# A change to a kernel

A Trainium2 kernel in raw Bass. Each change is traced through the code before it is run; then its result is given, and at the end why.

## The inputs

From the reference program:

~~~python
D_MODEL = 1024
BATCH = 1
SEQ = 1024
DEPTH = 1
DEC_BATCH = 8
DEC_SEQ = 1
PAST_LEN = 1024
PAGE_SIZE = 128
CHUNK = 128
A_GROUPS = 8
A_GROUP_DIM = 64
A_WIDTH = A_GROUPS * A_GROUP_DIM
HEAD_DIM = 64
HEADS_PER_GROUP = 4
DILATION_GROUPS = ((128, 1), (512, 4), (2048, 16))
N_DGROUPS = len(DILATION_GROUPS)
B_QK_WIDTH = N_DGROUPS * HEADS_PER_GROUP * HEAD_DIM
B_OUT_WIDTH = HEADS_PER_GROUP * HEAD_DIM
ROPE_THETA = 10000.0
IN_SPLITS = (A_WIDTH, 2 * A_WIDTH, 2 * A_WIDTH + B_QK_WIDTH, 2 * A_WIDTH + 2 * B_QK_WIDTH,
             2 * A_WIDTH + 3 * B_QK_WIDTH, 2 * A_WIDTH + 3 * B_QK_WIDTH + D_MODEL)
IN_WIDTH = 2 * A_WIDTH + 3 * B_QK_WIDTH + 2 * D_MODEL
N_EXPERT_GROUPS = 4
EXPERTS_PER_GROUP = 8
N_EXPERTS = N_EXPERT_GROUPS * EXPERTS_PER_GROUP
TOP_K = 2
D_EXPERT = 512
MOE_BLOCK = 128
EPS = 1e-6
kernel_name = 'gated_gmlp_dilated_swa_hiermoe_step'
~~~

The reference program's inputs, by name, type and shape:

~~~text
x_prompt: float32 [1, 1024, 1024]
x_sample: float32 [8, 1, 1024]
cache_kv_g0: float32 [1, 8, 128, 2, 4, 64]
cache_kv_g1: float32 [1, 8, 512, 2, 4, 64]
cache_kv_g2: float32 [1, 8, 1024, 2, 4, 64]
norm1_g: float32 [1, 1024]
w_in: float32 [1, 1024, 5376]
b_in: float32 [1, 5376]
a_ln_g: float32 [1, 512]
a_ln_b: float32 [1, 512]
w_spatial: float32 [1, 8, 128, 128]
b_spatial: float32 [1, 8, 128]
w_a_proj: float32 [1, 512, 1024]
w_b_proj: float32 [1, 256, 1024]
w_o: float32 [1, 1024, 1024]
norm2_g: float32 [1, 1024]
w_group_router: float32 [1, 1024, 4]
b_group_router: float32 [1, 4]
w_expert_router: float32 [1, 1024, 32]
b_expert_router: float32 [1, 32]
w_gate: float32 [1, 32, 1024, 512]
w_up: float32 [1, 32, 1024, 512]
w_down: float32 [1, 32, 512, 1024]
final_norm_g: float32 [1024]
~~~

## The kernel

This version passes the check below. Parts that the changes do not touch are left out, as marked.

~~~python
from contextlib import ExitStack
import numpy as np
import concourse.bass as bass
from concourse import mybir
from concourse.alu_op_type import AluOpType as ALU
ACT = mybir.ActivationFunctionType
F32 = mybir.dt.float32
F32R = mybir.dt.float32r
I32 = mybir.dt.int32
X = mybir.AxisListType.X
P = 128
D = 1024
KD = D // P
SEQ = 1024
NS = 8
TOK = SEQ + NS
NT = SEQ // P
TILES = NT + 1
# ... lines 19 to 25 left out
H = 4
DH = 64
HW = H * DH
# ... lines 29 to 31 left out
NE = 32
# ... lines 33 to 35 left out
BLK = 128
NBMAX = (2 * TOK + NE * (BLK - 1)) // BLK
CW = 256
AR = HW + 2 * H
COL_U, COL_VA, COL_Q, COL_K, COL_V = 0, AW, 2 * AW, 2 * AW + NG * HW, 2 * AW + 2 * NG * HW
# ... lines 41 to 67 left out
def rows(t):
    return P if t < NT else NS
# ... lines 70 to 88 left out
def build(nc, a, out):
    ctx = ExitStack()
    with ctx:
        front = []
        def sem(name):
            front.append(nc.alloc_semaphore(name))
            return front[-1]
        def sem_b(name):
            return ctx.enter_context(nc.semaphore(name))
# ... lines 98 to 109 left out
        class Region:
            def __init__(self, at, end=top):
                self.at, self.end = at, end
            def __call__(self, name, shape, dt=F32):
                size = int(np.prod(shape[1:])) * 4
                t = nc.alloc_sbuf_tensor_at(name, shape, dt, offset=self.at)
                self.at += (size + 31) // 32 * 32
                assert self.at <= self.end, (name, self.at, self.end)
                return t
# ... lines 119 to 123 left out
        blk_e = keep("block_expert", [1, NBMAX + 1], I32)
        nblk = keep("n_blocks", [1, 2], I32)
        bcol = keep("bias_columns", [P, ZW // P])
        eps = keep("epsilon", [P, 1])
        mv = keep("va_moments", [P, TILES, 2])
        ss = keep("square_sums", [P, TILES])
        rstd = keep("rstd", [P, TILES])
        hh_at = keep.at
        r0 = Region(hh_at)
        hh = r0("h_T_hi", [P, KD, TOK], F32R)
        hl = r0("h_T_lo", [P, KD, TOK], F32R)
        raw_at = r0.at
        raw = r0("w_raw", [P, 2, KD, CW])
        wh = r0("w_hi", [P, 2, KD, CW], F32R)
        wl = r0("w_lo", [P, 2, KD, CW], F32R)
        r1_at = r0.at
# ... lines 140 to 154 left out
        kv_p = [out[2 + g].rearrange("l b s two h e -> (l b s) two (h e)") for g in range(NG)]
        kv_s = [out[5 + g].rearrange("l b s two h e -> (l b s) two (h e)") for g in range(NG)]
# ... lines 157 to 162 stand in the diff
        kT = r1("k_T", [P, 2, SEQ])
        vg = r1("v_group", [P, NT, HW])
        cs = r1("cos_sin", [P, TILES, 2 * DH])
        brow = r1("bias_row", [P, 2, CW])
        prob = r1("prob", [P, H, 2 * P])
        probT = r1("prob_T", [P, 2 * H, P])
        rec = r1("record", [P, 4, AR])
        mask = r1("mask_band", [P, 2 * P])
        mask2 = r1("mask_residues", [P, P])
# ... lines 172 to 184 stand in the diff
        s_bcol = sem("bias_columns_ready")
        s_eps = sem("epsilon_set")
        s_sq = sem("squares_summed")
        s_hn = sem("h_normed")
        s_hT = sem("h_transposed")
        s_hh = sem("h_hi_ready")
        s_hl = sem("h_lo_ready")
# ... lines 192 to 194 left out
        s_wh = sem("w_hi_ready")
        s_wl = sem("w_lo_ready")
# ... lines 197 to 246 left out
        with nc.Block() as block:
            @block.sync
            def _(sp):
                def load_x(t):
                    if t >= 3:
                        sp.wait_ge(s_hT, t - 2)
                    sp.dma_start(xin[0:rows(t), t % 3, :], x_rows[t]).then_inc(s_x[t % 3], 16)
                def load_chunk(c):
                    kind, _, col = CHUNKS[c]
                    if c >= 2:
                        sp.wait_ge(s_wl, c - 1)
                    sp.dma_start(raw[:, c % 2], w_in_v[:, :, col:col + CW]).then_inc(s_w[c % 2], 16)
# ... lines 259 to 263 left out
                sp.dma_start(ident[:], a["c_ident"]).then_inc(s_const, 16)
                sp.dma_start(g1row[:], a["norm1_g"][0].partition_broadcast(P)).then_inc(s_const, 16)
# ... lines 266 to 276 stand in the diff
                sp.dma_start(mask[:], a["c_mask"]).then_inc(s_const, 16)
                sp.dma_start(mask2[:], a["c_mask2"]).then_inc(s_const, 16)
                def store_rows(i):
                    c, t, _ = STEPS[i]
                    kind, g, _ = CHUNKS[c]
                    if kind in "qk":
                        if stores(i):
# ... lines 284 to 299 left out
                def store_record(n):
                    g, j = ATT[n]
                    sp.wait_ge(s_rec, n + 1)
# ... lines 303 to 308 stand in the diff
                            g = CHUNKS[c][1]
                            if g:
# ... lines 311 to 321 left out
                    sp.wait_ge(s_recd[s], 16 * rec_stored(max(n for n in range(len(ATT)) if n % 4 == s)))
                sp.wait_ge(s_vo, 16 * v_stored(NG - 1))
# ... lines 324 to 330 stand in the diff
                    slot = RPOS[i] % 3
                    pool.wait_ge(s_z, DPOS[i] + 1)
# ... lines 333 to 337 left out
                    t0 = ropet[0:r, 0, :].rearrange("p (h e) -> p h e", h=H)
                    t1 = ropet[0:r, 1, :].rearrange("p (h e) -> p h e", h=H)
                    pool.tensor_tensor(t0, z, cosb, ALU.mult).then_inc(s_pool, 1)
                    pool.tensor_tensor(t1[:, :, 0:32], z[:, :, 32:DH], sin_lo, ALU.mult).then_inc(s_pool, 1)
                    pool.tensor_tensor(t1[:, :, 32:DH], z[:, :, 0:32], sin_hi, ALU.mult).then_inc(s_pool, 1)
# ... lines 343 to 349 left out
                    pool.tensor_tensor(rot[0:r, slot, :], ropet[0:r, 0, :], ropet[0:r, 1, :], ALU.add) \
# ... lines 351 to 353 left out
            def _(act):
                def h_hi(t):
                    r = rows(t)
                    act.wait_ge(s_hT, t + 1)
                    for half in range(2):
                        src = bank(3 + 2 * (t % 2) + half).rearrange("p (k q) -> p k q", k=4)[:, :, 0:r]
                        nc.scalar.copy(hh[:, 4 * half:4 * half + 4, t * P:t * P + r], src).then_inc(s_hh, 1)
                act.wait_ge(s_const, 16 * 3)
# ... lines 362 to 378 stand in the diff
                        act.wait_ge(s_pj, FIRST_STEP[c - 1])
# ... lines 380 to 387 stand in the diff
                        c, n, j = STEPS[i]
# ... lines 389 to 391 left out
                        nc.scalar.activation(uT[:, f, j * TC:(j + 1) * TC], bank(i % 2)[:, 0:TC],
                                             ACT.Gelu_apprx_tanh,
                                             bias=bcol[:, COL_U // P + f:COL_U // P + f + 1]).then_inc(s_fm, 1)
# ... lines 395 to 405 left out
                    if i in AT_STEP:
# ... lines 407 to 410 left out
                        for h in range(H):
                            e = nc.scalar.activation(prob[:, h, k0:2 * P], prob[:, h, k0:2 * P], ACT.Exp,
                                                     bias=rec[:, b % 4, HW + h:HW + h + 1],
                                                     accum_out=rec[:, b % 4, HW + H + h:HW + H + h + 1])
                        e.then_inc(s_ex, 1)
                    if i >= 1 and i - 1 < NSTEP and CHUNKS[STEPS[i - 1][0]][0] == "va":
                        c, t, _ = STEPS[i - 1]
                        half = va[0:rows(t), t, CHUNKS[c][1] * CW:(CHUNKS[c][1] + 1) * CW]
# ... lines 419 to 421 left out
            def _(dve):
                link = chain_of(dve, s_dve)
# ... lines 424 to 429 stand in the diff
                        dve.wait_ge(s_hh, 2 * t + half + 1)
                        src = bank(3 + 2 * (t % 2) + half).rearrange("p (k q) -> p k q", k=4)[:, :, 0:r]
                        cols = slice(t * P, t * P + r)
# ... lines 433 to 456 stand in the diff
                        c, t, _ = STEPS[i]
                        kind, g, _ = CHUNKS[c]
                        r = rows(t)
# ... lines 460 to 472 left out
                        else:
# ... lines 474 to 477 left out
                                dve.wait_ge(s_ro[RPOS[i] % 3], 16 * ring_stored(RPOS[old]))
# ... lines 479 to 484 stand in the diff
                        nc.vector.tensor_copy(rec[:, b % 4, 0:HW], bank(7)[:, 0:HW]).then_inc(s_rec, 1)
# ... lines 486 to 491 left out
                    if i in AT_STEP:
                        b = AT_STEP[i]
                        g, j = ATT[b]
                        k0 = 0 if has_prev(g, j) else P
                        m = (mask2[:, :] if g == 2 else mask[:, k0:2 * P]).unsqueeze(1)
                        dve.wait_ge(s_sc, b + 1)
                        if b == 0:
                            dve.wait_ge(s_const, 16 * 5)
                        if b:
                            dve.wait_ge(s_pT, b)
                        if b >= 4:
                            dve.wait_ge(s_recd[b % 4], 16 * rec_stored(b - 4))
                        for pair in range(2):
                            src = bank(3 + pair).rearrange("p (h k) -> p h k", h=2)[:, :, k0:2 * P]
                            nc.vector.scalar_tensor_tensor(
                                prob[:, pair:H:2, k0:2 * P], src, SCALE,
                                m.to_broadcast([P, 2, 2 * P - k0]), ALU.mult, ALU.add).then_inc(s_sb, 1)
                        dve.wait_ge(s_sb, 2 * b + 2)
                        nc.vector.tensor_reduce(rec[:, b % 4, HW:HW + H], prob[:, :, k0:2 * P], X, ALU.max,
                                                negate=True).then_inc(s_nm, 1)
                    if i >= 2 and i - 2 < NSTEP and CHUNKS[STEPS[i - 2][0]][:2] == ("va", 1):
                        t = STEPS[i - 2][1]
                        r = rows(t)
# ... lines 515 to 518 left out
                        dve.wait_ge(s_ln, t + 1)
            @block.tensor
# ... lines 521 to 527 stand in the diff
                        pe.wait_ge(s_hl, 2 * (t - 1))
                    for k in range(KD):
# ... lines 530 to 540 stand in the diff
                    if i >= 2:
                        wait_evicted(pe, i - 2)
                    for k in range(KD):
                        H_, L_ = wh[:, c % 2, k], wl[:, c % 2, k]
# ... lines 545 to 549 left out
                        else:
                            dst = bank(i % 2)[0:rows(t), 0:CW]
# ... lines 552 to 556 left out
                                                 stop=(k == KD - 1 and n == 2))
                    m.then_inc(s_pj, 1)
# ... lines 559 to 564 stand in the diff
                        if n:
                            pe.wait_ge(s_qk, n)
# ... lines 567 to 639 left out
        def split_hi_chunk(act, c):
            act.wait_ge(s_w[c % 2], 16 * (c // 2 + 1))
            nc.scalar.activation(wh[:, c % 2].rearrange("p k n -> p (k n)"),
                                 raw[:, c % 2].rearrange("p k n -> p (k n)"), ACT.Copy).then_inc(s_wh, 1)
        def split_lo_chunk(dve, c):
            dve.wait_ge(s_wh, c + 1)
            nc.vector.tensor_tensor(wl[:, c % 2].rearrange("p k n -> p (k n)"),
                                    raw[:, c % 2].rearrange("p k n -> p (k n)"),
                                    wh[:, c % 2].rearrange("p k n -> p (k n)").bitcast(F32),
                                    ALU.subtract).then_inc(s_wl, 1)
        with nc.Block() as block:
            @block.sync
            def _(sp):
# ... lines 653 to 664 left out
                for c in range(NC1, NC1 + 2):
                    col = CHUNKS[c][2]
                    sp.dma_start(raw[:, c % 2], w_in_v[:, :, col:col + CW]).then_inc(s_w[c % 2], 16)
# ... lines 668 to 671 left out
            def _(pool):
                pool.wait_ge(s_mc, 16 * 8)
                for t in range(TILES):
                    r = rows(t)
                    pool.wait_ge(s_nv, t + 1)
                    pool.tensor_tensor(va[0:r, t, :], va[0:r, t, :], lng[0:r, :], ALU.mult).then_inc(s_pool, 1)
                    pool.wait_ge(s_pool, 3 * len(ROTATED) + t + 1)
                    pool.tensor_tensor(va[0:r, t, :], va[0:r, t, :], lnb[0:r, :], ALU.add).then_inc(s_vn, 1)
            @block.scalar
            def _(act):
                nc.scalar.activation(mv[:, 0:NT, 1], mv[:, 0:NT, 1], ACT.Sqrt, bias=eps[:]).then_inc(s_sd, 1)
                nc.scalar.activation(mv[0:NS, NT, 1:2], mv[0:NS, NT, 1:2], ACT.Sqrt,
                                     bias=eps[0:NS, :]).then_inc(s_sd, 1)
# ... lines 685 to 692 left out
            def _(dve):
# ... lines 694 to 698 left out
                for t in range(TILES):
                    r = rows(t)
                    nc.vector.tensor_scalar(va[0:r, t, :], va[0:r, t, :], mv[0:r, t, 0:1], mv[0:r, t, 1:2],
                                            ALU.subtract, ALU.mult).then_inc(s_nv, 1)
                dve.wait_ge(s_mc, 16 * 8)
                for half in range(2):
                    dve.wait_ge(s_wsT, half + 1)
                    nc.vector.tensor_tensor(wsT[:, 4 * half:4 * half + 4, :],
                                            bank(6 + half).rearrange("p (g t) -> p g t", g=4),
                                            causal[:].unsqueeze(1).to_broadcast([P, 4, P]),
                                            ALU.mult).then_inc(s_wsm, 1)
                split_lo_chunk(dve, NC1)
                split_lo_chunk(dve, NC1 + 1)
                for t in range(TILES):
# ... lines 713 to 716 left out
                    if t == NT:
# ... lines 718 to 722 left out
                        nc.vector.tensor_tensor(v8, v8, b00[:].unsqueeze(2).to_broadcast([NS, 8, 64]),
                                                ALU.add).then_inc(s_smix, 1)
                        dve.wait_ge(s_mx, TILES)
                        nc.vector.tensor_tensor(sa4, ps4, uT[:, :, cols], ALU.mult).then_inc(s_sa, 1)
                    else:
# ... lines 728 to 731 left out
                        nc.vector.tensor_tensor(sa4, sa4, uT[:, :, cols], ALU.mult).then_inc(s_sa, 1)
                    dve.wait_ge(s_sah, t + 1)
                    nc.vector.tensor_tensor(sal[:, :, cols], sa4, sah[:, :, cols].bitcast(F32),
                                            ALU.subtract).then_inc(s_sal, 1)
# ... lines 736 to 798 left out
        with nc.Block() as block:
# ... lines 800 to 838 left out
            def _(act):
                def group_exp(g):
                    nk = CACHED[g]
                    act.wait_ge(s_snm, g + 1)
                    nc.scalar.activation(prs[:, 0:nk], prs[:, 0:nk], ACT.Exp, bias=sst[:, g, 0:1],
                                         accum_out=sst[:, g, 1:2]).then_inc(s_sex, 1)
# ... lines 845 to 866 left out
            def _(dve):
                link = chain_of(dve, s_cd)
                def group_scores(g):
# ... lines 870 to 875 left out
                    nc.vector.tensor_reduce(ssc[0:nk, :],
                                            kc[0:nk, :, 0:HW].rearrange("p b (h e) -> p b h e", h=H),
                                            X, ALU.add).then_inc(s_ss, 1)
# ... lines 879 to 889 left out
                def combine(t):
# ... lines 891 to 914 left out
                    nc.vector.tensor_tensor(nrm[0:r, 0:n], lo.unsqueeze(1).to_broadcast([r, n, H]), nm,
                                            ALU.subtract).then_inc(s_cdf, 1)
# ... lines 917 to 930 left out
                    else:
                        link(red)
                        vs = new[:].rearrange("p (g w) c -> p g w c", g=NG)
                        for g in range(NG):
# ... lines 935 to 937 left out
                            add = nc.vector.tensor_tensor(ocm[0:NS, :], ocm[0:NS, :], vs[:, g, 2, :], ALU.add)
                            if g < NG - 1:
                                link(add)
                        add.then_inc(s_oc, 1)
                for t in range(TILES + 1):
# ... lines 943 to 947 left out
                    if t:
# ... lines 949 to 951 left out
                        nc.vector.tensor_tensor(ol_[:, :, cols], bank(6)[:, 0:2 * r].rearrange("p (a q) -> p a q", a=2),
                                                oh_[:, :, cols].bitcast(F32), ALU.subtract).then_inc(s_ol, 1)
# ... lines 954 to 1007 left out
        with nc.Block() as block:
            @block.sync
            def _(sp):
# ... lines 1011 to 1022 left out
                sp.dma_start(ys_d[FULL * BLK:].rearrange("(b p) c -> p b c", p=P),
                             zero[:].unsqueeze(1).to_broadcast([P, NBMAX - FULL, D])).then_inc(s_zf, 16)
                for u in range(NU):
                    if u + 1 < NU:
                        load_unit(u + 1)
                    if u + 2 < NU:
                        c = NC1 + u + 2
                        sp.wait_ge(s_wl, c - 1)
# ... lines 1031 to 1044 left out
            def _(act):
# ... lines 1046 to 1051 left out
                for s, (u, n, j) in enumerate(GS):
# ... lines 1053 to 1062 left out
                    nc.scalar.activation(sig[:, s % 2], bank(s % 2)[:, 0:TC], ACT.Sigmoid,
                                         bias=bcol[:, f:f + 1]).then_inc(s_sg, 1)
            @block.vector
            def _(dve):
                def unit_lo(u):
                    dve.wait_ge(s_abh, u + 1)
                    nc.vector.tensor_tensor(abl[:, u % 2, 0:proj_k(u)], abr[:, 0:proj_k(u)],
                                            abh[:, u % 2, 0:proj_k(u)].bitcast(F32), ALU.subtract).then_inc(s_abl, 1)
                unit_lo(0)
                nm = 0
                for s, (u, n, j) in enumerate(GS):
# ... lines 1074 to 1086 left out
                    else:
# ... lines 1088 to 1092 left out
                        nc.vector.tensor_tensor(dst, dst, prd[:, nm % 2], ALU.add).then_inc(s_mg, 1)
                        nm += 1
            @block.tensor
            def _(pe):
                for s, (u, n, j) in enumerate(GS):
                    c = NC1 + u
                    tok, col = slice(j * TC, (j + 1) * TC), slice(n * P, (n + 1) * P)
                    pe.wait_ge(s_wl, c + 1)
# ... lines 1101 to 1126 left out
        x2 = r5("x_mixed", [P, 2, D])
        h2 = r5("moe_rows", [P, 2, D])
        h2T = r5("moe_T", [P, 2, KD, P])
        jk5 = r5("square_junk2", [P, D])
# ... lines 1131 to 1143 left out
        s_x2 = sem_b("x_mixed_ready")
        s_x2o = [sem_b(f"x_mixed_stored{i}") for i in range(2)]
        s_sq5 = sem_b("squares2_summed")
# ... lines 1147 to 1154 left out
        with nc.Block() as block:
            @block.sync
            def _(sp):
                wo_v = a["w_o"][0].rearrange("(k p) n -> p k n", p=P)
                def load_wo(c):
                    if c >= 2:
                        sp.wait_ge(s_wol, c - 1)
                    sp.dma_start(raw[:, c % 2], wo_v[:, :, c * CW:(c + 1) * CW]).then_inc(s_wo[c % 2], 16)
                def load_tile(t):
                    r = rows(t)
                    if t >= 2:
                        sp.wait_ge(s_mtl, t - 1)
                        sp.wait_ge(s_x2, 2 * (t - 1))
# ... lines 1168 to 1185 left out
                for t in range(TILES):
                    r = rows(t)
                    if t + 2 < TILES:
                        load_tile(t + 2)
                    sp.wait_ge(s_x2, 2 * (t + 1))
                    sp.dma_start(x2_d[t * P:t * P + r], x2[0:r, t % 2, :]).then_inc(s_x2o[t % 2], 16)
# ... lines 1192 to 1198 left out
            def _(act):
                def tile_hi(t):
                    r = rows(t)
# ... lines 1202 to 1205 left out
                def wo_hi(c):
                    act.wait_ge(s_wo[c % 2], 16 * (c // 2 + 1))
                    nc.scalar.copy(woh[:, :, c * CW:(c + 1) * CW], raw[:, c % 2]).then_inc(s_woh, 1)
# ... lines 1209 to 1213 left out
                for t in range(TILES + 1):
                    if t + 1 < TILES:
# ... lines 1216 to 1224 stand in the diff
                    if t:
                        r = rows(t - 1)
# ... lines 1227 to 1232 left out
            def _(dve):
                link = chain_of(dve, s_c5)
                def tile_lo(t):
                    r = rows(t)
                    dve.wait_ge(s_mth, t + 1)
                    nc.vector.tensor_tensor(mtl[:, t % 2, :, 0:r], mtr[:, t % 2, :, 0:r],
                                            mth[:, t % 2, :, 0:r].bitcast(F32), ALU.subtract).then_inc(s_mtl, 1)
                def wo_lo(c):
                    dve.wait_ge(s_woh, c + 1)
                    nc.vector.tensor_tensor(wol[:, :, c * CW:(c + 1) * CW], raw[:, c % 2],
                                            woh[:, :, c * CW:(c + 1) * CW].bitcast(F32),
                                            ALU.subtract).then_inc(s_wol, 1)
# ... lines 1245 to 1249 left out
                for t in range(TILES + 1):
                    if t + 1 < TILES:
                        tile_lo(t + 1)
                    if t < TILES:
                        r = rows(t)
# ... lines 1255 to 1257 left out
                            dve.wait_ge(s_x2o[t % 2], 16 * (t // 2))
                        for half in range(2):
# ... lines 1260 to 1265 stand in the diff
                            dve.wait_ge(s_rc, 16 * 6)
                        if t >= 2:
                            dve.wait_ge(s_h2o[t % 2], 16 * (t // 2))
                            dve.wait_ge(s_h2T, t - 1)
                        nc.vector.scalar_tensor_tensor(h2[0:r, t % 2, :], x2[0:r, t % 2, :], rstd[0:r, t:t + 1],
                                                       g2row[0:r, :], ALU.mult, ALU.mult).then_inc(s_h2, 1)
                    if t:
                        r = rows(t - 1)
                        dve.wait_ge(s_rt, t)
                        nc.vector.tensor_tensor(logits[0:r, t - 1, :], bank(6)[0:r, 0:36], brr[0:r, :],
                                                ALU.add).then_inc(s_lg, 1)
            @block.tensor
            def _(pe):
                for t in range(TILES + 1):
                    if t < TILES:
                        r = rows(t)
                        pe.wait_ge(s_mtl, t + 1)
                        if t >= 2:
                            pe.wait_ge(s_x2, 2 * (t - 1))
# ... lines 1285 to 1294 left out
                    if t:
                        r = rows(t - 1)
# ... lines 1297 to 1349 left out
        with nc.Block() as block:
# ... lines 1351 to 1364 left out
            def _(dve):
# ... lines 1366 to 1380 left out
                V.tensor_tensor(ge[:], gl, col(gmx[:], 4), ALU.subtract).then_inc(s_ge, 1)
# ... lines 1382 to 1391 left out
                V.tensor_tensor(v12[:, 1], v12[:, 1], v12[:, 0], ALU.subtract).then_inc(s_vd, 1)
                link(V.tensor_tensor(msk[:], oh1[:], oh2[:], ALU.add))
                V.tensor_tensor(msk[:], msk[:], col(valid[:]), ALU.mult).then_inc(s_mk, 1)
# ... lines 1395 to 1454 left out
        UN = 6
# ... lines 1456 to 1459 left out
        xg = r7("block_rows", [P, D])
# ... lines 1461 to 1466 left out
        yb = r7("block_out", [P, D])
        s_ui = [sem_b(f"expert_half_in{u}") for u in range(UN)]
# ... lines 1469 to 1483 left out
        def over_blocks(eng, body, n):
            body(0)
            body(1)
            with eng.Fori(2, NBMAX) as b:
                with eng.If(b < n):
                    body(b)
        def later(b, d):
            return not isinstance(b, int) or b >= d
        with nc.Block() as block:
# ... lines 1493 to 1511 stand in the diff
                landed = pool.alloc_register("tokens_landed")
                tab_v = tab_d.rearrange("(b p) o -> b p o", p=P)
                def body(b):
                    if later(b, 1):
                        pool.wait_ge(s_xg, 16 * b)
                    pool.dma_start(idx[:], tab_v[bass.ds(b, 1)].rearrange("b p o -> (b p) o")).then_inc(s_ix, 16)
                    pool.reg_mov(landed, 16 * b + 16)
                    pool.wait_ge(s_ix, 16)
                    pool.wait_ge(s_ix, landed)
                    if later(b, 1):
                        pool.wait_ge(s_xT, b)
                    pool.indirect_dma_start(xg[:], None, h2_d[:, :],
                                            bass.IndirectOffsetOnAxis(ap=idx[:, 0:1], axis=0)).then_inc(s_xg, 16)
                over_blocks(pool, body, n)
            @block.scalar
            def _(act):
                n = act.value_load(nblk[0:1, 0:1], min_val=2 * TOK // BLK, max_val=NBMAX)
                last2 = act.value_load(nblk[0:1, 1:2], min_val=2 * TOK // BLK - 2, max_val=NBMAX - 2)
                def split_hi(m, b):
                    for u in (2 * m, 2 * m + 1):
                        act.wait_ge(s_ui[u], 16 * b + 16)
                        if later(b, 1):
                            act.wait_ge(s_um[m], 2 * b - 1 + u % 2)
                        nc.scalar.copy(weh[:, u], wraw[:, u]).then_inc(s_uh[m], 1)
                def silu(b):
                    act.wait_ge(s_um[0], 2 * b + 2)
                    if later(b, 1):
# ... lines 1539 to 1557 left out
                def body(b):
                    split_hi(0, b)
                    if later(b, 1):
                        silu(b - 1)
                    rows_hi(b)
                    split_hi(1, b)
                    if later(b, 2):
                        out_rows(b - 2)
                    if later(b, 1):
                        hidden_hi(b - 1)
                        split_hi(2, b - 1)
# ... lines 1569 to 1579 left out
            def _(dve):
                n = dve.value_load(nblk[0:1, 0:1], min_val=2 * TOK // BLK, max_val=NBMAX)
                last2 = dve.value_load(nblk[0:1, 1:2], min_val=2 * TOK // BLK - 2, max_val=NBMAX - 2)
                def split_lo(m, b):
                    for u in (2 * m, 2 * m + 1):
                        dve.wait_ge(s_uh[m], 2 * b + 1 + u % 2)
                        nc.vector.tensor_tensor(wel[:, u], wraw[:, u], weh[:, u].bitcast(F32),
                                                ALU.subtract).then_inc(s_ul[m], 1)
                def hidden(b):
# ... lines 1589 to 1592 left out
                    nc.vector.tensor_tensor(hid[:], bank(1), sil[:], ALU.mult).then_inc(s_hd, 1)
                def rows_lo(b):
                    for half in range(2):
                        dve.wait_ge(s_xh, 2 * b + half + 1)
                        nc.vector.tensor_tensor(
                            xTl[:, 4 * half:4 * half + 4].rearrange("p k q -> p (k q)"), bank(2 + half),
                            xTh[:, 4 * half:4 * half + 4].rearrange("p k q -> p (k q)").bitcast(F32),
                            ALU.subtract).then_inc(s_xl, 1)
                def hidden_lo(b):
                    dve.wait_ge(s_th, b + 1)
                    nc.vector.tensor_tensor(hTl[:].rearrange("p k q -> p (k q)"), bank(4),
                                            hTh[:].rearrange("p k q -> p (k q)").bitcast(F32),
                                            ALU.subtract).then_inc(s_tl, 1)
                def body(b):
                    split_lo(0, b)
                    if later(b, 1):
                        hidden(b - 1)
                    rows_lo(b)
                    split_lo(1, b)
                    if later(b, 1):
                        hidden_lo(b - 1)
                        split_lo(2, b - 1)
# ... lines 1615 to 1619 left out
            def _(pe):
                n = pe.value_load(nblk[0:1, 0:1], min_val=2 * TOK // BLK, max_val=NBMAX)
                last2 = pe.value_load(nblk[0:1, 1:2], min_val=2 * TOK // BLK - 2, max_val=NBMAX - 2)
# ... lines 1623 to 1668 left out
                def body(b):
                    rows_T(b)
                    if later(b, 2):
                        down(b - 2)
                    if later(b, 1):
                        hidden_T(b - 1)
                    gate_up(0, b)
                    gate_up(1, b)
                over_blocks(pe, body, n)
                down(last2)
                hidden_T(last2 + 1)
                down(last2 + 1)
        r8 = Region(hh_at)
        y1 = r8("first_rows", [P, 2, D])
        y2 = r8("second_rows", [P, 2, D])
        xf = r8("x_rows_final", [P, 2, D])
        yo = r8("y_out", [P, 2, D])
        jk8 = r8("square_junk3", [P, D])
        gfr = r8("final_norm_row", [P, D])
        s_gf = sem_b("final_gain_in")
        s_yi = [sem_b(f"expert_rows_in{i}") for i in range(2)]
        s_xf = [sem_b(f"x_final_in{i}") for i in range(2)]
        s_f1 = sem_b("first_added")
        s_f2 = sem_b("second_added")
        s_sq8 = sem_b("squares3_summed")
        s_r8 = sem_b("scale3_ready")
        s_fo = sem_b("y_ready")
        s_out = [sem_b(f"y_stored{i}") for i in range(2)]
        y_rows = [out[0][0, t * P:(t + 1) * P] for t in range(NT)] + [out[1].rearrange("b s d -> (b s) d")]
        with nc.Block() as block:
            @block.sync
            def _(sp):
                sp.dma_start(gfr[:], a["final_norm_g"].partition_broadcast(P)).then_inc(s_gf, 16)
                for t in range(TILES + 1):
                    if t < TILES:
                        r = rows(t)
# ... lines 1705 to 1707 left out
                    if t:
                        r = rows(t - 1)
# ... lines 1710 to 1714 left out
            def _(pool):
                for t in range(TILES):
                    r = rows(t)
                    for k, y in enumerate((y1, y2)):
                        if t >= 2:
                            pool.wait_ge(s_f2 if k else s_fo, t - 1)
                        pool.indirect_dma_start(y[0:r, t % 2, :], None, ys_d[:, :],
                                                bass.IndirectOffsetOnAxis(ap=dest[0:r, t, k:k + 1], axis=0)) \
                            .then_inc(s_yi[t % 2], 16)
            @block.scalar
# ... lines 1725 to 1733 stand in the diff
            @block.vector
            def _(dve):
                dve.wait_ge(s_gf, 16)
                for t in range(TILES + 1):
                    if t < TILES:
                        r = rows(t)
                        dve.wait_ge(s_yi[t % 2], 32 * (t // 2 + 1))
                        dve.wait_ge(s_xf[t % 2], 16 * (t // 2 + 1))
                        nc.vector.scalar_tensor_tensor(y1[0:r, t % 2, :], y1[0:r, t % 2, :], gate2[0:r, t, 0:1],
                                                       xf[0:r, t % 2, :], ALU.mult, ALU.add).then_inc(s_f1, 1)
# ... lines 1744 to 1749 stand in the diff
                        dve.wait_ge(s_sq8, 2 * t)
                        nc.vector.reciprocal(rstd[0:r, t - 1:t], ss[0:r, t - 1:t]).then_inc(s_r8, 1)
                        dve.wait_ge(s_r8, t)
                        if t >= 3:
                            dve.wait_ge(s_out[p], 16 * ((t - 1) // 2))
                        nc.vector.scalar_tensor_tensor(yo[0:r, p, :], y1[0:r, p, :], rstd[0:r, t - 1:t],
                                                       gfr[0:r, :], ALU.mult, ALU.mult).then_inc(s_fo, 1)
# ... lines 1757 to 1760 left out
_OUTS = [(1, SEQ, D), (NS, 1, D)] + [(1, 1, KEEP[g], 2, H, DH) for g in range(NG)] + \
        [(1, NS, 1, 2, H, DH)] * NG + [(1, NS, 1, AW)]
def _constants():
# ... lines 1764 to 1767 left out
    c["c_mask"] = np.where(band, f(0), f(NEG)).astype(f)
    c["c_mask2"] = np.where(((q - k) % 2 == 0) & (k <= q), f(0), f(NEG)).astype(f)
# ... lines 1770 to 1782 left out
    c["c_ramp"] = np.concatenate([NEG_GROUPS - np.arange(NEG_GROUPS), NE - np.arange(NE),
                                  np.arange(NBMAX + 1), BLK * np.arange(TILES)]).astype(f)
# ... lines 1785 to 1801 left out
~~~

## The check

Each version is built for the chip and then run in the instruction-level simulator with its race detector on. The run must end, and the outputs must be finite and agree with the reference within bounds. A version can fail by a data race, a semaphore race, a deadlock, NaN or inf, wrong values, a read of memory that it has not written, or a refusal by the build. The simulator fills memory that was never written with NaN and refuses most reads of bytes that still belong to an earlier tile.

## Change 1, to the kernel above

~~~diff
--- before.py
+++ after.py
@@ -157,6 +157,7 @@
         v_chunk = out[8].rearrange("l b s c -> (l b s) c")
         r1 = Region(r1_at)
         va = r1("va", [P, TILES, AW])
+        u_at = r1.at
         uT = r1("u_T", [P, 4, TOK])
         r1b_at = r1.at
         qT = r1("q_T", [P, 2, SEQ])
@@ -172,13 +173,13 @@
         lnst = r1("ln_stats", [P, 16])
         zr = r1("z_rows", [P, 2, HW])
         rot = r1("rotated", [P, 3, HW])
-        rx = Region(r1b_at)
+        ropet = r1("rope_term", [P, 2, HW])
+        rx = Region(u_at, r1b_at)
         xin = rx("x_in", [P, 3, D])
+        g1row = rx("norm1_row", [P, D])
+        rx = Region(r1_at, u_at)
         junk = rx("square_junk", [P, D])
-        g1row = rx("norm1_row", [P, D])
         brows = rx("bias_rows", [ZW // P, P])
-        rl = Region(r1.at)
-        ropet = rl("rope_term", [P, 2, HW])
         s_const = sem("const_in")
         s_x = [sem(f"x_in{i}") for i in range(3)]
         s_bT = sem("bias_transposed")
@@ -266,11 +267,8 @@
                 for t in range(3):
                     load_x(t)
                 sp.dma_start(brows[:], a["b_in"][0].rearrange("(j p) -> j p", p=P)).then_inc(s_const, 16)
-                for t in range(3, TILES):
-                    load_x(t)
                 sp.dma_start(raw[:, 0], w_in_v[:, :, CHUNKS[0][2]:CHUNKS[0][2] + CW]).then_inc(s_w[0], 16)
                 sp.dma_start(raw[:, 1], w_in_v[:, :, CHUNKS[1][2]:CHUNKS[1][2] + CW]).then_inc(s_w[1], 16)
-                sp.wait_ge(s_hT, TILES)
                 for c in range(2):
                     sp.dma_start(brow[:, c], a["b_in"][0, CHUNKS[c][2]:CHUNKS[c][2] + CW].partition_broadcast(P)) \
                       .then_inc(s_b[c], 16)
@@ -303,6 +301,8 @@
                     sp.dma_start(perm_rows(att_d[g, 0:SEQ], g, j), rec[:, n % 4, :]) \
                       .then_inc(s_recd[n % 4], 16)
                 for i in range(NSTEP + 3):
+                    if i + 3 < TILES:
+                        load_x(i + 3)
                     c = STEPS[i][0] if i < NSTEP else None
                     if i < NSTEP and i == FIRST_STEP[c]:
                         if CHUNKS[c][0] == "q":
@@ -324,7 +324,6 @@
             @block.gpsimd
             def _(pool):
                 link = chain_of(pool, s_pool)
-                pool.wait_ge(s_hT, TILES)
                 for i in ROTATED:
                     c, t, _ = STEPS[i]
                     g, r, n = CHUNKS[c][1], rows(STEPS[i][1]), ROTPOS[i]
@@ -362,17 +361,6 @@
                 act.wait_ge(s_eps, 2)
                 act.wait_ge(s_bT, 1)
                 nc.scalar.copy(bcol[:], bank(0)[:, 0:ZW // P]).then_inc(s_bcol, 1)
-                for t in range(TILES):
-                    r = rows(t)
-                    act.wait_ge(s_x[t % 3], 16 * (t // 3 + 1))
-                    nc.scalar.activation(junk[0:r, :], xin[0:r, t % 3, :], ACT.Square,
-                                         accum_out=ss[0:r, t:t + 1]).then_inc(s_sq, 1)
-                    if t:
-                        h_hi(t - 1)
-                    act.wait_ge(s_sq, 2 * t + 1)
-                    nc.scalar.activation(ss[0:r, t:t + 1], ss[0:r, t:t + 1], ACT.Sqrt, scale=1.0 / D,
-                                         bias=eps[0:r, :]).then_inc(s_sq, 1)
-                h_hi(TILES - 1)
                 def split_hi(c):
                     act.wait_ge(s_w[c % 2], 16 * (c // 2 + 1))
                     if c >= 2:
@@ -380,8 +368,20 @@
                     nc.scalar.activation(wh[:, c % 2].rearrange("p k n -> p (k n)"),
                                          raw[:, c % 2].rearrange("p k n -> p (k n)"),
                                          ACT.Copy).then_inc(s_wh, 1)
+                def norm_root(t):
+                    r = rows(t)
+                    act.wait_ge(s_sq, 2 * t + 1)
+                    nc.scalar.activation(ss[0:r, t:t + 1], ss[0:r, t:t + 1], ACT.Sqrt, scale=1.0 / D,
+                                         bias=eps[0:r, :]).then_inc(s_sq, 1)
+                norm_root(0)
+                norm_root(1)
+                h_hi(0)
                 split_hi(0)
+                h_hi(1)
                 for i in range(NSTEP + 3):
+                    if i + 2 < TILES:
+                        norm_root(i + 2)
+                        h_hi(i + 2)
                     if i < NSTEP and STEPS[i][0] + 1 < NC1 and i == FIRST_STEP[STEPS[i][0]] + 1:
                         split_hi(STEPS[i][0] + 1)
                     if i < NSTEP and CHUNKS[STEPS[i][0]][0] == "u":
@@ -424,6 +424,12 @@
                 nc.vector.memset(eps[:], EPS).then_inc(s_eps, 1)
                 nc.vector.memset(logits[:, NT, :], 0.0).then_inc(s_eps, 1)
                 dve.wait_ge(s_const, 16 * 3)
+                def split_lo(c):
+                    dve.wait_ge(s_wh, c + 1)
+                    nc.vector.tensor_tensor(wl[:, c % 2].rearrange("p k n -> p (k n)"),
+                                            raw[:, c % 2].rearrange("p k n -> p (k n)"),
+                                            wh[:, c % 2].rearrange("p k n -> p (k n)").bitcast(F32),
+                                            ALU.subtract).then_inc(s_wl, 1)
                 def h_lo(t):
                     r = rows(t)
                     for half in range(2):
@@ -433,24 +439,26 @@
                         ks = slice(4 * half, 4 * half + 4)
                         nc.vector.tensor_tensor(hl[:, ks, cols], src, hh[:, ks, cols].bitcast(F32),
                                                 ALU.subtract).then_inc(s_hl, 1)
-                for t in range(TILES):
+                def norm_rows(t):
                     r = rows(t)
+                    xr = xin[0:r, t % 3, :]
+                    dve.wait_ge(s_x[t % 3], 16 * (t // 3 + 1))
+                    if t:
+                        dve.wait_ge(s_sq, 2 * t)
+                    nc.vector.tensor_tensor_reduce(junk[0:r, :], xr, xr, 1.0, 0.0, ALU.mult, ALU.add,
+                                                   ss[0:r, t:t + 1]).then_inc(s_sq, 1)
                     dve.wait_ge(s_sq, 2 * (t + 1))
                     rs = rstd[0:r, t:t + 1]
                     link(nc.vector.reciprocal(rs, ss[0:r, t:t + 1]))
-                    nc.vector.scalar_tensor_tensor(xin[0:r, t % 3, :], xin[0:r, t % 3, :], rs, g1row[0:r, :],
-                                                   ALU.mult, ALU.mult).then_inc(s_hn, 1)
-                    if t:
-                        h_lo(t - 1)
-                h_lo(TILES - 1)
-                def split_lo(c):
-                    dve.wait_ge(s_wh, c + 1)
-                    nc.vector.tensor_tensor(wl[:, c % 2].rearrange("p k n -> p (k n)"),
-                                            raw[:, c % 2].rearrange("p k n -> p (k n)"),
-                                            wh[:, c % 2].rearrange("p k n -> p (k n)").bitcast(F32),
-                                            ALU.subtract).then_inc(s_wl, 1)
+                    nc.vector.scalar_tensor_tensor(xr, xr, rs, g1row[0:r, :], ALU.mult, ALU.mult).then_inc(s_hn, 1)
+                norm_rows(0)
+                norm_rows(1)
+                h_lo(0)
                 split_lo(0)
+                h_lo(1)
                 for i in range(NSTEP + 3):
+                    if i + 2 < TILES:
+                        norm_rows(i + 2)
                     if i < NSTEP and STEPS[i][0] + 1 < NC1 and i == FIRST_STEP[STEPS[i][0]] + 1:
                         split_lo(STEPS[i][0] + 1)
                     if i in DPOS:
@@ -479,6 +487,8 @@
                             dst = rot[0:r, RPOS[i] % 3, :]
                         nc.vector.tensor_tensor(dst, bank(i % 2)[0:r, 0:CW], brow[0:r, c % 2, :],
                                                 ALU.add).then_inc(s_z, 1)
+                    if i + 2 < TILES:
+                        h_lo(i + 2)
                     if i >= 2 and i - 2 in AT_STEP:
                         b = AT_STEP[i - 2]
                         dve.wait_ge(s_pv, b + 1)
@@ -521,7 +531,7 @@
             def _(pe):
                 pe.wait_ge(s_const, 16 * 3)
                 nc.tensor.transpose(bank(0)[:, 0:ZW // P], brows[:], ident[0:ZW // P, 0:ZW // P]).then_inc(s_bT, 1)
-                for t in range(TILES):
+                def norm_T(t):
                     r = rows(t)
                     pe.wait_ge(s_hn, t + 1)
                     if t >= 2:
@@ -530,11 +540,14 @@
                         dst = bank(3 + 2 * (t % 2) + k // 4)[:, (k % 4) * P:(k % 4) * P + r]
                         m = nc.tensor.transpose(dst, xin[0:r, t % 3, k * P:(k + 1) * P], ident[0:r, 0:r])
                     m.then_inc(s_hT, 1)
+                norm_T(0)
+                norm_T(1)
                 def project(i):
                     c, t, j = STEPS[i]
                     kind, g, _ = CHUNKS[c]
+                    if i < TILES:
+                        pe.wait_ge(s_hl, 2 * (i + 1))
                     if i == 0:
-                        pe.wait_ge(s_hl, 2 * TILES)
                         pe.wait_ge(s_bcol, 1)
                     if i == FIRST_STEP[c]:
                         pe.wait_ge(s_wl, c + 1)
@@ -559,6 +572,8 @@
                 for i in range(NSTEP + 3):
                     if i < NSTEP:
                         project(i)
+                    if i + 2 < TILES:
+                        norm_T(i + 2)
                     if i >= 2 and i - 2 in TPOS:
                         n = TPOS[i - 2]
                         pe.wait_ge(s_rope, ROTPOS[i - 2] + 1)
@@ -1216,9 +1231,6 @@
                         tile_hi(t + 1)
                     if t < TILES:
                         r = rows(t)
-                        act.wait_ge(s_x2, 2 * (t + 1))
-                        nc.scalar.activation(jk5[0:r, :], x2[0:r, t % 2, :], ACT.Square,
-                                             accum_out=ss[0:r, t:t + 1]).then_inc(s_sq5, 1)
                         act.wait_ge(s_sq5, 2 * t + 1)
                         nc.scalar.activation(ss[0:r, t:t + 1], ss[0:r, t:t + 1], ACT.Sqrt, scale=1.0 / D,
                                              bias=eps[0:r, :]).then_inc(s_sq5, 1)
@@ -1260,6 +1272,9 @@
                             cols = slice(512 * half, 512 * half + 512)
                             nc.vector.tensor_tensor(x2[0:r, t % 2, cols], bank(2 * (t % 2) + half)[0:r, :],
                                                     xo[0:r, t % 2, cols], ALU.add).then_inc(s_x2, 1)
+                        dve.wait_ge(s_x2, 2 * (t + 1))
+                        nc.vector.tensor_tensor_reduce(jk5[0:r, :], x2[0:r, t % 2, :], x2[0:r, t % 2, :], 1.0, 0.0,
+                                                       ALU.mult, ALU.add, ss[0:r, t:t + 1]).then_inc(s_sq5, 1)
                         dve.wait_ge(s_sq5, 2 * t + 2)
                         link(nc.vector.reciprocal(rstd[0:r, t:t + 1], ss[0:r, t:t + 1]))
                         if t == 0:
@@ -1493,19 +1508,25 @@
             @block.sync
             def _(sp):
                 n = sp.value_load(nblk[0:1, 0:1], min_val=2 * TOK // BLK, max_val=NBMAX)
+                last2 = sp.value_load(nblk[0:1, 1:2], min_val=2 * TOK // BLK - 2, max_val=NBMAX - 2)
                 gate_v = a["w_gate"][0].rearrange("e (u k p) n -> e u p k n", u=2, p=P)
                 up_v = a["w_up"][0].rearrange("e (u k p) n -> e u p k n", u=2, p=P)
                 down_v = a["w_down"][0].rearrange("e (u k p) n -> e u p k n", u=2, p=P)
-                def body(b):
+                def load(b, halves):
                     e = sp.value_load(blk_e[0:1, bass.ds(b, 1)], min_val=0, max_val=NE - 1)
-                    for u in range(UN):
+                    for u in halves:
                         if later(b, 1):
                             sp.wait_ge(s_ul[u // 2], 2 * b - 1 + u % 2)
                         src = (gate_v, up_v, down_v)[u // 2]
                         sp.dma_start(wraw[:, u].rearrange("p (k n) -> p k n", k=(2 if u >= 4 else 4)),
                                      src[bass.ds(e, 1), u % 2].rearrange("o p k n -> (o p) k n")) \
                             .then_inc(s_ui[u], 16)
+                def body(b):
+                    load(b, range(4))
+                    if later(b, 1):
+                        load(b - 1, range(4, UN))
                 over_blocks(sp, body, n)
+                load(last2 + 1, range(4, UN))
             @block.gpsimd
             def _(pool):
                 n = pool.value_load(nblk[0:1, 0:1], min_val=2 * TOK // BLK, max_val=NBMAX)
@@ -1725,9 +1746,6 @@
             def _(act):
                 for t in range(TILES):
                     r = rows(t)
-                    act.wait_ge(s_f2, t + 1)
-                    nc.scalar.activation(jk8[0:r, :], y1[0:r, t % 2, :], ACT.Square,
-                                         accum_out=ss[0:r, t:t + 1]).then_inc(s_sq8, 1)
                     act.wait_ge(s_sq8, 2 * t + 1)
                     nc.scalar.activation(ss[0:r, t:t + 1], ss[0:r, t:t + 1], ACT.Sqrt, scale=1.0 / D,
                                          bias=eps[0:r, :]).then_inc(s_sq8, 1)
@@ -1744,6 +1762,9 @@
                         dve.wait_ge(s_f1, t + 1)
                         nc.vector.scalar_tensor_tensor(y1[0:r, t % 2, :], y2[0:r, t % 2, :], gate2[0:r, t, 1:2],
                                                        y1[0:r, t % 2, :], ALU.mult, ALU.add).then_inc(s_f2, 1)
+                        dve.wait_ge(s_f2, t + 1)
+                        nc.vector.tensor_tensor_reduce(jk8[0:r, :], y1[0:r, t % 2, :], y1[0:r, t % 2, :], 1.0, 0.0,
+                                                       ALU.mult, ALU.add, ss[0:r, t:t + 1]).then_inc(s_sq8, 1)
                     if t:
                         r = rows(t - 1)
                         p = (t - 1) % 2
~~~

### Trace

1. The hunks, in order.
 - Regions: `xin` and `g1row` move into [u_at, r1b_at), `junk` and `brows` into [r1_at, u_at), and `ropet` into `r1`.
 - SP preamble: loads 3..8 of x and `sp.wait_ge(s_hT, TILES)` go away. `load_x(i + 3)` enters the step loop.
 - Pool: its `s_hT` wait goes away.
 - ACT: squares leave ACT. `norm_root` and `h_hi` are spread over the steps. Touches `ss`, `s_sq`, `hh`.
 - DVE: `norm_rows` with `tensor_tensor_reduce`, `split_lo` moved up, `h_lo` spread. Touches `junk`, `xin`, `ss`, `rstd`, `s_sq`, `s_hn`, `s_hl`.
 - PE: `norm_T` spread, banks 3-6, with a `s_hl` wait per step.
 - Output mix block: the square moves to DVE. Touches `jk5`, `ss`, `s_sq5`.
 - Expert loads: the down halves are loaded one block late. Touches `wraw`, `s_ui`, `s_ul`.
 - Final block: the square moves to DVE. Touches `jk8`, `ss`, `s_sq8`.

2. Space. `uT` takes 4*1032*4 = 16512 bytes. `xin` takes 12288 and `g1row` 4096, 16384 together, so they fit. `va` has 9*512*4 = 18432 bytes, which hold `junk` (4096) and `brows` (512 per partition). Can `uT` or `va` be written while these live? The change waits `s_hl` for `2 * (i + 1)` at steps i = 0..8, so the first nine steps are laid out as token tiles. The contents of CHUNKS are left out, so the chunk kinds there cannot be confirmed. No failure follows from the printed lines.

3. SP preamble, `s_const`. The increments in issue order are now `ident`, `g1row`, three x loads on `s_x`, `brows`, two weight chunks on `s_w`, two `brow` loads on `s_b`, then `mask` and `mask2`, each mask adding 16 to `s_const`. `mask` stands directly after the hunk's last line, so no line is hidden between them. `load_x(0..2)` has no wait, because its wait needs t >= 3.
 - The consumers are `act.wait_ge(s_const, 16 * 3)`, `dve.wait_ge(s_const, 16 * 3)` and `pe.wait_ge(s_const, 16 * 3)`.
 - Can 48 be met without the first three DMAs? Before the change, SP held `mask` until `s_hT` reached 9. That needed PE's transposes, which stand behind PE's own wait for 48, and `s_hn`, which stands behind DVE's. `s_hT` also passed through ACT's wait, since the norm needed ACT.
 - That ordering line is removed. All five DMAs can be in flight while the count climbs to 80.
 - The Trainium skill's page on DMA says completion is not FIFO per issuing engine, that HWDGE engines post their +1s separately, and that two DMAs in flight sharing one semaphore let early completions fill the count. So 48 can be made of `ident`, `g1row` and `mask`, or of partial counts, while `brows` has not landed. PE then transposes `brows[:]` early.
 - This does not close. It is a wait that different increments can meet.

4. Opening norm, `s_sq`. DVE's square for t adds 1 (to 2t+1), and ACT's root adds 1 (to 2t+2). Could one engine's add stand in for the other's? `norm_rows(t)` issues `dve.wait_ge(s_sq, 2 * t)` before its reduce, so t=1 waits for 2, t=4 for 8 and t=8 for 16. ACT waits 2t+1. The adds strictly alternate, and the reciprocal waits `2 * (t + 1)`. This closes. The in-place product on `xr` comes after that wait, so the reduce's reads are done.

5. Deadlock in the pipeline.
 - Before the loop, DVE norms tiles 0 and 1, PE transposes both, ACT copies `hh` and DVE makes `hl`.
 - Step 0: PE projects on `s_hl` >= 2, then `norm_T(2)` needs `s_hn` >= 3 and `s_hl` >= 2. DVE's `norm_rows(2)` precedes its drain of step 0, and ACT's `norm_root(2)` precedes its `h_hi(2)`. Each supplier comes first.
 - Step 3: `norm_rows(5)` uses slot 2 at count 32. SP issued `load_x(5)` at its i = 2, on `s_hT` >= 3, given by `norm_T(2)` in PE step 0.
 - Last, i = 6: tile 8, loaded at SP i = 5 on `s_hT` >= 6, given by `norm_T(5)` at PE step 3.
 No cycle is seen. Several SP waits are left out.

6. Banks 3-6. `norm_T(t)` reuses the bank pair of t-2 after `s_hl` >= 2(t-1), and DVE's lo pass follows ACT's copy through `s_hh`. Attention also uses banks 3 and 4. AT_STEP is left out, so its first step cannot be compared with step 6.

7. Mix block. DVE adds both halves, waits `s_x2` >= 2(t+1), squares, and waits `s_sq5` >= 2t+2 before moving on. The next square therefore follows ACT's root, so the count alternates and closes.

8. Expert loads. Trip 0 loads halves 0-3. Trip 1 loads 0-3 of block 1 and 4-5 of block 0 with no wait, since `later(0, 1)` is false. Trip b loads 4-5 of b-1 after `s_ul[2]` >= 2(b-1)-1+u%2, which is block b-2's lo split. The tail `load(last2 + 1, ...)` covers block n-1 if `last2` is n-2, as its bounds suggest. ACT and DVE split halves 4 and 5 of b-1 at trip b, so the supply matches.

9. Final block, `s_sq8`. Iteration t of DVE issues the square for t with +1, then, if t, `dve.wait_ge(s_sq8, 2 * t)` and the reciprocal of `ss[..., t-1]`. ACT adds 1 per root after waiting 2t+1.
 - At t=0 the square makes 1. At t=1 DVE squares tile 1 before its wait for 2, with no wait on ACT's root of tile 0.
 - Two DVE adds alone reach 2, so the reciprocal can read `ss` column 0 before or during ACT's `Sqrt`.
 - In the old form only ACT added, in its own order, so 2 meant that the root was done. Unlike steps 4 and 7, no line here forces alternation.
 - This is a second wait that a different increment can meet, and a data race on `ss` behind it.

10. `tensor_tensor_reduce` has SBUF operands, both inputs the same tile, and an SBUF accumulator, which is legal by memory and quadrant. Its argument order cannot be verified from the printed lines.

11. Weighing. The `s_const` fault is met first: five DMAs share one count, with waits at 48 at the head of three engines, and it holds by structure. The `s_sq8` fault is of the same kind at the far end. Both are semaphore waits that the wrong increment can satisfy, so a semaphore race is the forecast. A data race on `ss` or a stale `brows` read is the less likely first report.

Verdict before the run: it fails with a semaphore race (chance of passing: 4 in 100).

### Result

The version failed with a semaphore race.

~~~text
SemaphoreRace: Activation (I-812) waits for semaphore $100 const_in >= 48, which can be met by SP (I-88) (incremented it to 16), SP (I-89) (incremented it to 32), SP (I-93) (incremented it to 48) and also by SP (I-93) (incremented it to 48), SP (I-98) (incremented it to 64), SP (I-99) (incremented it to 80): on hardware the wait may pass after either.
~~~

## Trying a fix

Step 3 found this: Activation's wait for `const_in` >= 48 counts I-88, I-89 and I-93, but the unheld mask loads I-98 and I-99 can also supply increments. SP must hold the masks until 48. Step 9's `s_sq8` slip needs a wait for ACT's root before DVE's next square.

~~~diff
--- before.py
+++ after.py
@@ -273,4 +273,5 @@
                     sp.dma_start(brow[:, c], a["b_in"][0, CHUNKS[c][2]:CHUNKS[c][2] + CW].partition_broadcast(P)) \
                       .then_inc(s_b[c], 16)
+                sp.wait_ge(s_const, 16 * 3)
                 sp.dma_start(mask[:], a["c_mask"]).then_inc(s_const, 16)
                 sp.dma_start(mask2[:], a["c_mask2"]).then_inc(s_const, 16)
@@ -1764,4 +1765,6 @@
                                                        y1[0:r, t % 2, :], ALU.mult, ALU.add).then_inc(s_f2, 1)
                         dve.wait_ge(s_f2, t + 1)
+                        if t:
+                            dve.wait_ge(s_sq8, 2 * t)
                         nc.vector.tensor_tensor_reduce(jk8[0:r, :], y1[0:r, t % 2, :], y1[0:r, t % 2, :], 1.0, 0.0,
                                                        ALU.mult, ALU.add, ss[0:r, t:t + 1]).then_inc(s_sq8, 1)
~~~

The mask increments now follow the three that make 48, and those need nothing from later SP lines. In the final block ACT's root needs only the previous square, so the new wait for `2 * t` can end and the adds alternate. No space changes. The remaining risk is a left-out use of banks 3-6, `va` or `uT` in the first nine steps, or a hidden SP wait. Chance of passing: 82 in 100.

The patched version passed the check.

The run confirms that both hunks together pass; the patched version was not run on a chip. Holding the masks until 48 cures the reported fault, and SP's later loads and stores now also wait for those three DMAs. The `s_sq8` hunk restores the alternation, giving up the overlap of DVE's square with ACT's previous root. No run tested it alone. I-98 and I-99 are the mask loads: with `ident` as I-88, counting the printed SP DMAs in order gives `brows` as I-93 and the masks as I-98 and I-99.

## Why change 1 failed

The rule comes from the message: a wait that different increments can meet is refused. An increment that the wait does not count is safe when it is ordered after the wait or after the increments that the wait counts. Before the change, the masks stood behind `sp.wait_ge(s_hT, TILES)` and behind the `s_hT` waits of x tiles 3 to 8, all of which stood before the masks in SP's order. The change deleted the first and moved the others into the step loop, after the masks, so the masks were ordered neither after the waits for 48 nor after the three increments that those count. A chip could be harmed: 48 could be met with `brows`, `g1row` or `ident` not fully landed (not run).

The trace in hindsight. The forecast of a semaphore race was right. Step 3 decided it, and it holds. Its list of consumers leaves out DVE's `dve.wait_ge(s_const, 16 * 5)`, which is safe as it stands in the patched version, since it counts all five increments.

The first message settles step 3 only. Step 9's second fault, where DVE's squares alone bring `s_sq8` to 2, follows from the printed lines, but no run reported it: the patch mended it together with the first.

Steps 2, 5 and 6 rested partly on left-out lines (CHUNKS, SP waits, AT_STEP), and step 10 left the argument order open. That the patched version passed the check speaks for these places in the simulator only.

To carry over. When a change deletes a wait on a queue that issues DMAs, list the later DMAs it held back and check whether any increments a semaphore on which some wait asks for a smaller count. Such a DMA is safe if it is still ordered after that wait, or after the increments that the wait counts.
